# A change to a kernel

A Trainium2 kernel in raw Bass. Each change is traced through the code before it is run; then its result is given, and at the end why.

## The inputs

From the reference program:

~~~python
D_MODEL = 1024
BATCH = 1
SEQ = 512
DEPTH = 1
CHUNK = 64
HEAD_DIM = 64
N_HEADS_A = 8
N_HEADS_B = 8
WIDTH_A = N_HEADS_A * HEAD_DIM
WIDTH_B = N_HEADS_B * HEAD_DIM
Q_BLOCK = 128
LEFT_CHUNKS = 8
BAND_CHUNKS = LEFT_CHUNKS + 1
BAND = BAND_CHUNKS * CHUNK
REL_CLIP = 128
N_REL = 2 * REL_CLIP + 1
D_FF = 2816
EPS = 1e-6
N_MOD = 9
FORGET_BIAS_CENTER = 3.0
NEG_INF = -1e30
IN_SIZES = (WIDTH_A, WIDTH_A, WIDTH_A, N_HEADS_A, WIDTH_B, WIDTH_B, WIDTH_B, D_MODEL, D_MODEL)
IN_COLS = sum(IN_SIZES)
kernel_name = "hybrid_fox_chunkrel_macaron_block"
_drawn_inputs = setup_inputs
def setup_inputs(seed: int = 0) -> dict:
    key = jax.random.key(seed)
    ks = jax.random.split(key, 24)
    nrm = lambda k, shape, s: jax.random.normal(k, shape, jnp.float32) * s
    L, D = DEPTH, D_MODEL
    return {
        "x": nrm(ks[0], (BATCH, SEQ, D), 1.0),
        "c": nrm(ks[1], (BATCH, D), 1.0),
        "ada_w": nrm(ks[2], (L, D, N_MOD * D), 0.5 * D ** -0.5),
        "ada_b": nrm(ks[3], (L, N_MOD * D), 0.02),
        "norm_ffn1": 1.0 + nrm(ks[4], (L, D), 0.05),
        "ffn1_w_gate": nrm(ks[5], (L, D, D_FF), D ** -0.5),
        "ffn1_w_up": nrm(ks[6], (L, D, D_FF), D ** -0.5),
        "ffn1_w_down": nrm(ks[7], (L, D_FF, D), D_FF ** -0.5),
        "norm_mix": 1.0 + nrm(ks[8], (L, D), 0.05),
        "mix_w_in": nrm(ks[9], (L, D, IN_COLS), D ** -0.5),
        "forget_b": FORGET_BIAS_CENTER + nrm(ks[10], (L, N_HEADS_A), 0.1),
        "branch_gate_b": nrm(ks[11], (L, 2 * D), 0.02),
        "rel_bias": nrm(ks[12], (L, N_HEADS_B, N_REL), 0.5),
        "branch_w_a": nrm(ks[13], (L, WIDTH_A, D), WIDTH_A ** -0.5),
        "branch_w_b": nrm(ks[14], (L, WIDTH_B, D), WIDTH_B ** -0.5),
        "mix_w_out": nrm(ks[15], (L, D, D), D ** -0.5),
        "norm_ffn2": 1.0 + nrm(ks[16], (L, D), 0.05),
        "ffn2_w_gate": nrm(ks[17], (L, D, D_FF), D ** -0.5),
        "ffn2_w_up": nrm(ks[18], (L, D, D_FF), D ** -0.5),
        "ffn2_w_down": nrm(ks[19], (L, D_FF, D), D_FF ** -0.5),
        "final_norm": 1.0 + nrm(ks[20], (D,), 0.05),
    }
def setup_inputs(seed=0):
    import zlib
    import numpy as np
    out = dict(_drawn_inputs(seed))
    spreads = {}
    factors = {'ada_b': 4.029,
     'norm_ffn1': 7.643,
     'norm_mix': 8.0,
     'forget_b': 64.0,
     'branch_gate_b': 50.826,
     'rel_bias': 5.314,
     'norm_ffn2': 7.763}
    for name, (base, spread) in spreads.items():
        noise = np.random.default_rng([zlib.crc32(name.encode()), seed]).standard_normal(out[name].shape)
        drawn = base * np.exp(spread * noise) if base else spread * noise
        out[name] = __import__('jax').numpy.asarray(drawn.astype(out[name].dtype))
    for name, factor in factors.items():
        out[name] = (out[name] * factor).astype(out[name].dtype)
    return out
~~~

## The kernel

This version passes the check below. Parts that the changes do not touch are left out, as marked.

~~~python
from contextlib import ExitStack
import concourse.bass as bass
from concourse import mybir
ALU = mybir.AluOpType
ACT = mybir.ActivationFunctionType
F32 = mybir.dt.float32
F32R = mybir.dt.float32r
BF16 = mybir.dt.bfloat16
ds = bass.ds
P = 128
EPS = 1e-6
NEG_INF = -1e30
BIG = 3.0e38
def hybrid_block(nc, x, c, ada_w, ada_b, norm_ffn1, ffn1_w_gate, ffn1_w_up, ffn1_w_down,
                 norm_mix, mix_w_in, forget_b, branch_gate_b, rel_bias, branch_w_a, branch_w_b,
                 mix_w_out, norm_ffn2, ffn2_w_gate, ffn2_w_up, ffn2_w_down, final_norm, out):
    _, SEQ, D = x.shape
    DT = D // P
    TT = SEQ // P
    FF = ffn1_w_gate.shape[2]
    FT = FF // P
    HA = forget_b.shape[1]
    HB, N_REL = rel_bias.shape[1:]
    DH = 64
    WA, WB = HA * DH, HB * DH
    PAIRS = WA // P
    REL_CLIP = (N_REL - 1) // 2
    SCALE = DH ** -0.5
    N_MOD = ada_b.shape[1] // D
    UT = 8
    FREE = 2
    START = 1
    Y_START = START + 2
    assert SEQ == 512 and DT == 8 and FT == 22 and WA == WB == 512 and REL_CLIP == 128
    PARTS = [(0, 8), (8, 8), (16, 6)]
    U_GU1 = 0
    U_DN1 = U_GU1 + 2 * FT
    U_FA = U_DN1 + 3 * DT
    U_MIX = [U_FA + 1, 0]
    U_BR = [U_MIX[0] + 5 * PAIRS, 0]
    U_MIX[1] = U_BR[0] + DT // 2
    U_BR[1] = U_MIX[1] + 5 * PAIRS
    U_OUT = U_BR[1] + DT // 2
    U_GU2 = U_OUT + DT
    U_DN2 = U_GU2 + 2 * FT
    U_END = U_DN2 + 3 * DT
    OFF_A = (0, WA, 2 * WA)
    OFF_F = 3 * WA
    OFF_B = (3 * WA + HA, 3 * WA + HA + WB, 3 * WA + HA + 2 * WB)
    OFF_G = 3 * WA + HA + 3 * WB
    QKV_OFF = (OFF_A, OFF_B)
    T_ORDER = (3, 2, 0, 1)
    T_OFF = {3: 0, 2: 512, 0: 896, 1: 1024}
    J_PIECES = ((0,), (1, 3, 2))
    PIECE_COLS = (slice(0, 512), slice(512, 1280))
    J_OFF = {0: 0, 1: 512, 3: 896, 2: 1024}
    CW = 1280
    C_N1, C_NM, C_N2, C_AB, C_GB = 0, DT, 2 * DT, 3 * DT, 3 * DT + N_MOD * DT
    C_NF = C_GB + 2 * DT
    N_PRM = C_NF + DT
    M_SH = (0, 3 * DT, 6 * DT)
    M_SC = (DT, 4 * DT, 7 * DT)
    M_G = (2 * DT, 5 * DT, 8 * DT)
    ADA0, ADA1, ADA2 = 4, FT // 2, DT // 2
    AC, AC2 = 512, 384
    ROWS_V = (5, 5, 6, 6)
    N_LAST = ADA2 * AC2 // P
    assert (ADA0 + ADA1) * AC + ADA2 * AC2 == N_MOD * D
    ctx = ExitStack()
    with ctx:
        def sb(name, shape, dt=F32, stack=ctx):
            return stack.enter_context(nc.sbuf_tensor(name, shape, dt))
        def sem(name):
            return ctx.enter_context(nc.semaphore(name))
# ... lines 75 to 104 left out
            adas = sb("adas", [P, ADA0, DT, AC], stack=at_start)
            adasc = sb("adasc", [P, ADA0, AC], stack=at_start)
        in_ffn = ExitStack()
        with in_ffn:
            actH = sb("actH", [P, FT, SEQ], F32R, stack=in_ffn)
            actL = sb("actL", [P, FT, SEQ], F32R, stack=in_ffn)
            sg = sb("sg", [P, 2, SEQ], stack=in_ffn)
            pr = sb("pr", [P, 2, SEQ], stack=in_ffn)
            adaw = sb("adaw", [P, 2, DT // 2, AC], stack=in_ffn)
            adac = sb("adac", [P, AC], stack=in_ffn)
            adacH = sb("adacH", [P, AC], F32R, stack=in_ffn)
            adacL = sb("adacL", [P, AC], F32R, stack=in_ffn)
            adac2 = sb("adac2", [P, ADA2, AC2], stack=in_ffn)
        in_mix = ExitStack()
        with in_mix:
            gbuf = sb("gbuf", [P, DT, SEQ], stack=in_mix)
            oH = sb("oH", [P, PAIRS, SEQ], F32R, stack=in_mix)
            oL = sb("oL", [P, PAIRS, SEQ], F32R, stack=in_mix)
            ymix = sb("ymix", [P, DT, SEQ], stack=in_mix)
            prob = sb("prob", [P, 2, CW], stack=in_mix)
            ptH = sb("ptH", [P, CW], F32R, stack=in_mix)
            ptL = sb("ptL", [P, CW], F32R, stack=in_mix)
            qHH = sb("qHH", [P, 2, SEQ], F32R, stack=in_mix)
            kHL = sb("kHL", [P, 2, SEQ], F32R, stack=in_mix)
            qL = sb("qL", [P, SEQ], F32R, stack=in_mix)
            vT = sb("vT", [P, SEQ], stack=in_mix)
            vHL = sb("vHL", [P, 2, TT, P], F32R, stack=in_mix)
            osum = sb("osum", [P, SEQ], stack=in_mix)
            bias = sb("bias", [P, 2, SEQ], stack=in_mix)
            negmax = sb("negmax", [P, 2, TT], stack=in_mix)
            spare = sb("spare", [P, 2 * TT], stack=in_mix)
            rowsum = sb("rowsum", [P, 2, TT], stack=in_mix)
            rinv = sb("rinv", [P, 2, TT], stack=in_mix)
            fgate = sb("fgate", [HA, 6, SEQ], stack=in_mix)
            rel = sb("rel", [HB, N_REL], stack=in_mix)
            relx = sb("relx", [HB, SEQ + P], stack=in_mix)
        modrow = tmp[0:1, 0, :]
        modrows = prm_in[0:ADA1 * AC // P, :]
        xg = adaw[:, :, :, :].rearrange("p a b n -> p (a b) n")
        at_end = ExitStack()
        with at_end:
            y = sb("y", [P, TT, D], stack=at_end)
        bank = ctx.enter_context(nc.psum_tensor("bank", [P, 8, SEQ], F32))
        B_ADA, B_BC, B_SSQ, B_FA = 4, 4, 7, 7
        B_LAST = 5
        B_ADA_START = (3, 5, 6, 7)
        Y_BANK = ((0, 1, 2, 3), (4, 5, 6, 0))
        S_BANK = (2, 5)
        mod_d = nc.dram_tensor("mod_d", [1, ADA1 * AC], F32, kind="Internal").ap()
        negF_d = nc.dram_tensor("negF_d", [HA, SEQ], F32, kind="Internal").ap()
        relx_d = nc.dram_tensor("relx_d", [HB, SEQ + P], F32, kind="Internal").ap()
        relb_d = nc.dram_tensor("relb_d", [HB, P, SEQ], F32, kind="Internal").ap()
# ... lines 157 to 193 left out
        diag_done = sem("diag_done")
        bc_done = sem("bc_done")
        tmp_done = sem("tmp_done")
        hH_done = sem("hH_done")
        hL_done = sem("hL_done")
        ssq_ps = sem("ssq_ps")
        silu_done = [[sem(f"silu{n}_{j}") for j in range(2)] for n in range(2)]
        prod_done = [[sem(f"prod{n}_{j}") for j in range(2)] for n in range(2)]
        actH_done = [sem(f"actH_done{n}") for n in range(2)]
        actL_done = [sem(f"actL_done{n}") for n in range(2)]
        x_done = [[sem(f"x_done{n}_{j}") for j in range(2)] for n in range(3)]
        sq_done = [sem(f"sq_done{n}") for n in range(3)]
        ssqa_done = [sem(f"ssqa_done{n}") for n in range(3)]
        d_free = [sem(f"d_free{b}") for b in range(2)]
        fa_sem = sem("fa_sem")
        fa_act = sem("fa_act")
        negF_done = sem("negF_done")
        negF_out = sem("negF_out")
        rel_in = sem("rel_in")
        relx_done = sem("relx_done")
        relx_out = sem("relx_out")
        relb_out = sem("relb_out")
        bias_in = sem("bias_in")
        qhi = sem("qhi")
        v_copied = sem("v_copied")
        v_turned = sem("v_turned")
        vhi = sem("vhi")
        s_done = sem("s_done")
        biased = sem("biased")
        exp_done = sem("exp_done")
        rinv_done = sem("rinv_done")
        p_ready = sem("p_ready")
        p_turned = sem("p_turned")
        pthi = sem("pthi")
        pt_ready = sem("pt_ready")
        pv_done = sem("pv_done")
        olo_part = [sem(f"olo_part{h}") for h in range(2)]
        o_summed = [sem(f"o_summed{h}") for h in range(2)]
        ohi = [sem(f"ohi{h}") for h in range(2)]
        o_ready = [sem(f"o_ready{h}") for h in range(2)]
        gates_done = sem("gates_done")
        y_done = sem("y_done")
        yadd_done = sem("yadd_done")
        yhi = sem("yhi")
        yH_ready = sem("yH_ready")
        xg_done = sem("xg_done")
        yt_done = [sem(f"yt_done{e}") for e in range(2)]
        y_ready = [sem(f"y_ready{e}") for e in range(2)]
        out_sent = sem("out_sent")
        def head_rows(h):
            return slice(DH * h, DH * h + DH)
        def turned_v(h):
            return bank[:, 1, :].rearrange("p (a b) -> p a b", a=TT)[:, :, head_rows(h)]
        def f32(ap):
            return ap.bitcast(F32)
        def landed(base, stride, i, k):
            return 16 * ((base + k) // 2 + 1) + i * (8 * stride)
        def tiles_of(w, cols, n=UT, k0=0):
            return w.rearrange("a (k p) n -> p (a k) n", p=P)[:, k0:k0 + n, cols]
        def sp_load(sp, base, stride, i, k, src):
            s = (base + k) % 2
            n, w = src.shape[1], src.shape[2]
            sp.wait_ge(lo_done, base + k - 1 + FREE + i * stride)
            sp.dma_start(raw[s][:, :n * w].rearrange("p (k n) -> p k n", k=n), src).then_inc(raw_in[s], 16)
        def sp_ada(sp, done, i, q, col, width):
            sp.wait_ge(adaw_used[q], done + i + START)
            src = ada_w.rearrange("a (p k) n -> p (a k) n", k=DT)[:, 4 * q:4 * q + 4, ds(col, width)]
            sp.dma_start(adaw[:, q, :, :width], src).then_inc(adaw_in[q], 16)
        def sp_ffn(sp, w_gate, w_up, w_down, u_gu, u_dn, ada):
            def gate_up(i, k0):
                for k in range(k0, 4):
                    w = (w_gate, w_up)[k % 2]
                    sp_load(sp, u_gu, 4, i, k, tiles_of(w, ds(i * 2 * P + (k // 2) * P, P)))
                    if ada and k >= 2:
                        sp_ada(sp, 0, i, k - 2, i * AC + ADA0 * AC, AC)
            if ada:
# ... lines 270 to 272 left out
            with sp.Fori(0, DT // 2) as i:
                for k in range(6):
                    k0, n = PARTS[k % 3]
                    sp_load(sp, u_dn, 6, i, k, tiles_of(w_down, ds(i * 2 * P + (k // 3) * P, P), n, k0))
                    if ada and k < 2:
                        sp_ada(sp, ADA1, i, k, i * AC2 + (ADA0 + ADA1) * AC, AC2)
        def sp_pairs(sp, br):
            offs = QKV_OFF[br]
            with sp.Fori(0, PAIRS // 2) as i:
                for pp in range(2):
                    for k in range(5):
                        if k < 3:
                            cols = ds(i * 2 * P + offs[k] + pp * P, P)
                        else:
                            cols = ds(i * 4 * P + OFF_G + br * D + (2 * pp + k - 3) * P, P)
                        sp_load(sp, U_MIX[br], 10, i, 5 * pp + k, tiles_of(mix_w_in, cols))
        def sp_branch(sp, br):
            w = (branch_w_a, branch_w_b)[br]
            with sp.Fori(0, DT // 4) as i:
                for k in range(2):
                    sp_load(sp, U_BR[br], 2, i, k, tiles_of(w, ds(i * 4 * P + k * 2 * P, 2 * P), 4))
        def load_first_block(eng, b):
            for q in range(2):
                for m in range(2):
                    cols = slice(m * D + b * (AC // 2), m * D + (b + 1) * (AC // 2))
                    eng.dma_start(adas[:, b, 4 * q:4 * q + 4, m * (AC // 2):(m + 1) * (AC // 2)],
                                  ada_w.rearrange("a (p k) n -> p (a k) n", k=DT)[:, 4 * q:4 * q + 4, cols]
                                  ).then_inc(adas_in[b][q], 16)
        block = ctx.enter_context(nc.Block())
        @block.sync
        def _(sp):
# ... lines 304 to 316 left out
            load_first_block(sp, 3)
            sp_ffn(sp, ffn1_w_gate, ffn1_w_up, ffn1_w_down, U_GU1, U_DN1, True)
            sp_load(sp, U_FA, 0, 0, 0, tiles_of(mix_w_in, slice(OFF_F, OFF_F + P)))
            sp_pairs(sp, 0)
# ... lines 321 to 323 left out
            with sp.Fori(0, DT // 2) as i:
                for k in range(2):
                    sp_load(sp, U_OUT, 2, i, k, tiles_of(mix_w_out, ds(i * 2 * P + k * P, P)))
            sp_ffn(sp, ffn2_w_gate, ffn2_w_up, ffn2_w_down, U_GU2, U_DN2, False)
            for t in range(TT):
                for e in range(2):
                    sp.wait_ge(y_ready[e], t + 1)
                    cols = slice(e * SEQ, (e + 1) * SEQ)
                    sp.dma_start(out[0, t * P:(t + 1) * P, cols], y[:, t, cols]).then_inc(out_sent, 16)
            sp.wait_ge(out_sent, 16 * 2 * TT)
        @block.gpsimd
        def _(pool):
            pool.wait_ge(consts_v, 5)
            nc.gpsimd.affine_select(out=ident[:, :], in_=ident[:, :], compare_op=ALU.not_equal, fill=1.0, base=0,
                                    pattern=[[-1, P]], channel_multiplier=1).then_inc(ident_made, 1)
            nc.gpsimd.affine_select(out=mask[0][:, :], in_=mask[0][:, :], compare_op=ALU.is_ge, fill=NEG_INF, base=0,
                                    pattern=[[-1, P]], channel_multiplier=1).then_inc(masks_made, 1)
            def pair_biases(br):
                pool.wait_ge((negF_out, relb_out)[br], 16)
                with pool.Fori(0, PAIRS) as i:
                    pool.wait_ge(biased, i * 8 + 8 * PAIRS * br + START)
                    if br == 0:
                        src = negF_d[ds(i * 2, 2), :].partition_broadcast(P)
                    else:
                        src = relb_d.rearrange("h p s -> p h s")[:, ds(i * 2, 2), :]
                    pool.dma_start(bias[:, :, :], src).then_inc(bias_in, 16)
            for n in range(4):
                pool.wait_ge(ms_done, n + 1)
                nc.gpsimd.tensor_tensor(nrm[:, 1, :], nrm[:, 0, :], mhalf[:, :], ALU.pow).then_inc(pow_done, 1)
                if n == 0:
                    with pool.Fori(0, ADA1) as i:
                        pool.wait_ge(mod_done, i + 1 + START)
                        pool.dma_start(mod_d[:, ds(i * AC, AC)], modrow).then_inc(modrow_out, 16)
                    pool.wait_ge(modrow_out, 16 * ADA1)
                    pool.dma_start(modrows, mod_d.rearrange("a (r n) -> (a r) n", n=P)).then_inc(modrows_in, 16)
                if n == 1:
                    pool.wait_ge(unit_done, U_FA)
                    pool.dma_start(rel[:, :], rel_bias[0, :, :]).then_inc(rel_in, 16)
                    pool.wait_ge(negF_done, 1)
                    pool.dma_start(negF_d, fgate[:, 5, :]).then_inc(negF_out, 16)
                    pair_biases(0)
                    pool.wait_ge(relx_done, 2)
                    pool.dma_start(relx_d, relx[:, :]).then_inc(relx_out, 16)
                    pool.wait_ge(relx_out, 16)
                    pool.dma_start(relb_d, bass.AP(relx_d.tensor, P, [[SEQ + P, HB], [-1, P], [1, SEQ]])).then_inc(relb_out, 16)
                    pair_biases(1)
        @block.scalar
        def _(act):
            def wait_apart(s, v):
                act.wait_ge(s, v)
            def prep(base, stride, i, k, n=UT):
                u = base + k
                if u >= U_END:
                    return
                s = u % 2
                act.wait_ge(raw_in[s], landed(base, stride, i, k))
                if u >= 2:
                    act.wait_ge(unit_done, u - 1 + i * stride)
                nc.scalar.activation(wH[s][:, :n * P], raw[s][:, :n * P], ACT.Copy).then_inc(hi_done, 1)
            def normed(n):
                for d in range(DT):
                    act.wait_ge(tmp_done, n * DT + d + 1)
                    nc.scalar.activation(hH[:, d, :], tmp[:, d % 2, :], ACT.Identity,
                                         bias=mod[:, M_SH[n] + d:M_SH[n] + d + 1]).then_inc(hH_done, 1)
            def gate_up(n, u0, ada):
                with act.Fori(0, FT // 2) as i:
                    for k in range(4):
                        if ada and k == 3:
                            act.wait_ge(ada_step, i * DT + DT)
                            nc.scalar.activation(adacH[:, :], adac[:, :], ACT.Copy).then_inc(ada_hi, 1)
# ... lines 394 to 402 left out
            def squares(m, j, i):
                act.wait_ge(ssqa_done[m], i * 2 + j + START)
                wait_apart(x_done[m][j], i + 1 + START)
                nc.scalar.activation(tmp[:, j:j + 1, :], xT[:, ds(i * 2 + j, 1), :], ACT.Square).then_inc(sq_done[m], 1)
            def down(n, m, u0):
                def body(i):
                    for k in range(6):
                        if not (isinstance(i, int) and n == 1 and k >= 4):
                            prep(u0, 6, i, k + 2, PARTS[(k + 2) % 3][1])
                        if k % 3 == 2:
                            squares(m, k // 3, i)
                            if n == 1:
                                t = ds(i * 2 + k // 3, 1)
                                nc.scalar.activation(xg[:, t, :], xT[:, t, :], ACT.Copy,
                                                     scale=prm[:, ds(i * 2 + (C_NF + k // 3), 1)]).then_inc(xg_done, 1)
# ... lines 418 to 421 left out
            def forget_logs():
                act.wait_ge(fa_act, 2)
                nc.scalar.activation(fgate[:, 2, :], fgate[:, 1, :], ACT.Ln, bias=1.0).then_inc(fa_act, 1)
                act.wait_ge(fa_act, 3)
                nc.scalar.activation(fgate[:, 4, :], fgate[:, 2, :], ACT.Exp, scale=-1.0).then_inc(fa_act, 1)
            def pairs(br):
                u0 = U_MIX[br]
                def body(i, first=False):
                    for pp in range(2):
                        g = i * 2 + (4 * br + pp)
                        k0 = 5 * pp
                        for k, dst, sc in ((0, qHH, SCALE), (1, kHL, 1.0)):
                            prep(u0, 10, i, k0 + k + 2)
                            act.wait_ge(s_done, g * 8 + START)
                            act.wait_ge(unit_done, i * 10 + u0 + k0 + k + 1)
                            for other in range(2 - k):
                                for h in range(2):
                                    nc.scalar.activation(dst[head_rows(h ^ other), h, :], bank[head_rows(h), k, :], ACT.Copy,
                                                         scale=sc).then_inc(qhi, 1)
                            if first and pp == k == 0:
                                forget_logs()
                        act.wait_ge(unit_done, i * 10 + u0 + k0 + 3)
                        nc.scalar.activation(vT[:, :], bank[:, 0, :], ACT.Copy).then_inc(v_copied, 1)
                        prep(u0, 10, i, k0 + 4)
                        for h in range(2):
# ... lines 447 to 452 left out
                            if h == 0:
                                act.wait_ge(v_turned, g + 1)
                                for e in range(2):
                                    nc.scalar.activation(vHL[:, e, :, head_rows(e)], turned_v(e), ACT.Copy).then_inc(vhi, 1)
                        def gate(n):
                            wait_apart(unit_done, i * 10 + u0 + k0 + 4 + n)
                            col = i * 4 + C_GB + br * DT + 2 * pp + n
                            nc.scalar.activation(gbuf[:, ds(i * 4 + 2 * pp + n, 1), :], bank[:, n:n + 1, :], ACT.Identity,
                                                 bias=prm[:, ds(col, 1)]).then_inc(d_free[n], 1)
                        def turned_hi(h):
                            act.wait_ge(pv_done, g * 2 + h + START)
                            for n, cols in enumerate(PIECE_COLS):
                                act.wait_ge(p_turned, g * 4 + (2 * h + n + 1))
                                sbk = S_BANK[h]
                                nc.scalar.activation(ptH[:, cols], bank[:, sbk:sbk + 3, :].rearrange("p a b -> p (a b)")[:, cols],
                                                     ACT.Copy).then_inc(pthi, 1)
                        def out_part(h):
                            act.wait_ge(o_ready[h], g + START)
                            act.wait_ge(pv_done, g * 2 + h + 1 + START)
                            nc.scalar.activation(osum[head_rows(h), :], bank[head_rows(1 - h), S_BANK[h], :],
                                                 ACT.Copy).then_inc(olo_part[h], 1)
                        def out_hi(h):
                            wait_apart(o_summed[h], g + 1)
                            nc.scalar.activation(oH[head_rows(h), ds(i * 2 + pp, 1), :],
                                                 osum[head_rows(h), :].rearrange("p (a n) -> p a n", a=1), ACT.Copy).then_inc(ohi[h], 1)
                        turned_hi(0)
                        prep(u0, 10, i, k0 + 5)
# ... lines 480 to 493 left out
            def branch(br):
                act.wait_ge(d_free[0], 1 + 3 * PAIRS * (br + 1))
                act.wait_ge(d_free[1], 5 * PAIRS * (br + 1) + START)
                for d in range(DT):
                    nc.scalar.activation(gbuf[:, d, :], gbuf[:, d, :], ACT.Sigmoid).then_inc(gates_done, 1)
                with act.Fori(0, DT // 4) as i:
                    for k in range(2):
                        prep(U_BR[br], 2, i, k + 2)
                        if br == 1:
                            for e in range(2):
                                t = ds(i * 4 + 2 * k + e, 1)
                                wait_apart(yadd_done, i * 4 + (2 * k + e + 1))
                                nc.scalar.activation(hH[:, t, :], ymix[:, t, :], ACT.Copy).then_inc(yhi, 1)
# ... lines 507 to 550 left out
        def _(dve):
            V = nc.vector
            def wait_apart(s, v, at):
                dve.wait_ge(s, v)
                V.memset(at, 0.0)
            def prep(base, stride, i, k, n=UT):
                u = base + k
                if u >= U_END:
                    return
                s = u % 2
                dve.wait_ge(hi_done, u + 1 + i * stride)
                V.tensor_tensor(wL[s][:, :n * P], raw[s][:, :n * P], f32(wH[s][:, :n * P]), ALU.subtract).then_inc(lo_done, 1)
# ... lines 563 to 577 left out
            def ada_row(i):
                dve.wait_ge(ada_sum, i + 1)
                if not isinstance(i, int):
                    dve.wait_ge(modrow_out, i * 16)
                V.tensor_copy(modrow, bank[0:1, B_ADA, :]).then_inc(mod_done, 1)
# ... lines 583 to 626 left out
            def first_rows(b):
                for k in range(ROWS_V[b]):
                    if k % 4 == 0:
                        dve.wait_ge(adas_in[b][k // 4], 32)
                    if k == 0:
                        ins = V.tensor_scalar(adasc[:, b, :], adas[:, b, 0, :], csilu[:, 0:1], None, ALU.mult)
                    else:
                        dve.wait_ge(adas_step, sum(ROWS_V[:b]) + k)
                        ins = V.scalar_tensor_tensor(out=adasc[:, b, :], in0=adas[:, b, k, :], scalar=csilu[:, k:k + 1],
                                                     in1=adasc[:, b, :], op0=ALU.mult, op1=ALU.add)
                    ins.then_inc(adas_step, 1)
            def first_columns(b):
                def pick(t, c0, stride):
                    return t[:, c0:c0 + 2 * stride].rearrange("p (a d) -> p a d", a=2)
# ... lines 641 to 653 left out
            def scale_columns(n, g_col):
                V.scalar_tensor_tensor(out=gs[:, n, :], in0=mod[:, M_SC[n]:M_SC[n] + DT], scalar=1.0,
                                       in1=prm[:, g_col:g_col + DT], op0=ALU.add, op1=ALU.mult).then_inc(gs_done, 1)
            def gate_up(n, u0, ada):
                def body(i):
                    for k in range(4):
                        j = k // 2
                        if ada and k == 3:
                            dve.wait_ge(ada_hi, i + 1)
                            V.tensor_tensor(adacL[:, :], adac[:, :], f32(adacH[:, :]), ALU.subtract).then_inc(ada_lo, 1)
# ... lines 664 to 669 left out
                        if k % 2:
                            dve.wait_ge(actH_done[n], i * 2 + j + 1)
                            V.tensor_tensor(actL[:, ds(i * 2 + j, 1), :], pr[:, j:j + 1, :], f32(actH[:, ds(i * 2 + j, 1), :]),
                                            ALU.subtract).then_inc(actL_done[n], 1)
                        if ada and k < 3:
                            ada_rows(0, i, (range(4), range(4, 7), range(7, 8))[k], AC,
                                     adac[:, :].rearrange("p (a n) -> p a n", a=1))
                        if ada and k == 3:
                            ada_row(i)
                if ada:
# ... lines 680 to 682 left out
            def residual(m, j, i, b, u):
                dve.wait_ge(unit_done, u)
                V.scalar_tensor_tensor(out=xT[:, ds(i * 2 + j, 1), :], in0=bank[:, b:b + 1, :],
                                       scalar=gres[:, m, ds(i * 2 + j, 1)], in1=xT[:, ds(i * 2 + j, 1), :],
                                       op0=ALU.mult, op1=ALU.add).then_inc(x_done[m][j], 1)
            def add_squares(m, j, i):
                dve.wait_ge(sq_done[m], i * 2 + j + 1)
                dve.wait_ge(ssqa_done[m], i * 2 + j + START)
                V.tensor_tensor(ssqa[:, :], ssqa[:, :], tmp[:, j, :], ALU.add).then_inc(ssqa_done[m], 1)
            def down(n, m, u0, ada):
                def columns():
                    c0, c1 = ADA0 * AC // P, (ADA0 + ADA1) * AC // P
                    dve.wait_ge(ada_sum, ADA1 + 1)
                    V.tensor_tensor(mod[:, c0:c1], bank[:, B_ADA, 0:c1 - c0], prm[:, C_AB + c0:C_AB + c1], ALU.add).then_inc(mod_done, 1)
                    dve.wait_ge(mod_done, ADA1 + 1 + START)
                    V.tensor_scalar(gres[:, 0, :], mod[:, M_G[0]:M_G[0] + DT], 0.5, None, ALU.mult).then_inc(cols_done, 1)
                    scale_columns(1, C_NM)
                    V.tensor_copy(gres[:, 1, :], mod[:, M_G[1]:M_G[1] + DT]).then_inc(cols_done, 1)
                    dve.wait_ge(cols_done, 3)
                def body(i):
                    for k in range(6):
                        if ada and isinstance(i, int) and k == 2:
                            columns()
                        if k % 3 == 2:
                            residual(m, k // 3, i, 5 + k // 3, i * 6 + u0 + k + 1)
                        if not (isinstance(i, int) and n == 1 and k >= 4):
                            prep(u0, 6, i, k + 2, PARTS[(k + 2) % 3][1])
                        if k % 3 == 2:
                            add_squares(m, k // 3, i)
                        if ada and k in (1, 3):
                            ada_rows(ADA1, i, range(4 * (k // 2), 4 * (k // 2) + 4), AC2, adac2[:, ds(i, 1), :])
                if ada:
                    body(0)
                with dve.Fori(int(ada), DT // 2 - n) as i:
                    body(i)
                if n == 1:
                    body(DT // 2 - 1)
            def forget_sums():
                z = fgate
                dve.wait_ge(fa_act, 3)
                dve.wait_ge(d_free[0], 3)
                dve.wait_ge(fa_sem, 3)
                V.tensor_tensor(z[:, 0, :], z[:, 2, :], z[:, 3, :], ALU.add).then_inc(fa_sem, 1)
                dve.wait_ge(fa_act, 4)
                V.tensor_tensor(z[:, 5, :], z[:, 5, :], z[:, 4, :], ALU.mult).then_inc(fa_sem, 1)
                dve.wait_ge(fa_sem, 5)
                V.tensor_tensor(z[:, 0, :], z[:, 0, :], z[:, 5, :], ALU.add).then_inc(fa_sem, 1)
                dve.wait_ge(fa_sem, 6)
                V.tensor_tensor_scan(z[:, 5, :], ones[0:HA, 0:1].to_broadcast([HA, SEQ]), z[:, 0, :], 0.0,
                                     ALU.mult, ALU.add).then_inc(negF_done, 1)
            def pairs(br):
                u0 = U_MIX[br]
                def body(i, first=False):
                    for pp in range(2):
                        g = i * 2 + (4 * br + pp)
                        k0 = 5 * pp
                        prep(u0, 10, i, k0 + 2)
                        for h in range(2):
                            dve.wait_ge(qhi, g * 6 + 4)
                            V.scalar_tensor_tensor(out=qL[head_rows(h), :], in0=bank[head_rows(h), 0, :], scalar=SCALE,
                                                   in1=f32(qHH[head_rows(h), h, :]), op0=ALU.mult, op1=ALU.subtract).then_inc(d_free[0], 1)
                        if first and pp == 0:
                            forget_sums()
                        for h in range(2):
                            dve.wait_ge(qhi, g * 6 + 5 + h)
                            V.tensor_tensor(kHL[head_rows(1 - h), h, :], bank[head_rows(h), 1, :], f32(kHL[head_rows(h), h, :]),
                                            ALU.subtract).then_inc(d_free[1], 1)
                        prep(u0, 10, i, k0 + 3)
                        prep(u0, 10, i, k0 + 4)
                        def biased_scores(h):
                            for n, t in enumerate(T_ORDER):
                                w = P * (t + 1)
                                b0 = (0, SEQ - w)[br]
                                if n == 0:
                                    dve.wait_ge(bias_in, g * 16 + 16)
                                wait_apart(s_done, g * 8 + (h + (1, 5, 5, 7)[n]) + START, spare[:, 4 * h + n:4 * h + n + 1])
                                V.tensor_tensor_reduce(
                                    out=prob[:, h, T_OFF[t]:T_OFF[t] + w],
                                    in0=bank[:, S_BANK[h]:S_BANK[h] + 3, :].rearrange("p a b -> p (a b)")[:, T_OFF[t]:T_OFF[t] + w],
                                    in1=bias[:, h, b0:b0 + w], scale=-1.0, scalar=BIG, op0=ALU.add, op1=ALU.min,
                                    accum_out=negmax[:, h, t:t + 1]).then_inc(biased, 1)
                        def normalised(h):
                            dve.wait_ge(exp_done, g * 8 + (4 * h + 4))
                            V.reciprocal(rinv[:, h, :], rowsum[:, h, :]).then_inc(rinv_done, 1)
                            dve.wait_ge(rinv_done, g * 2 + h + 1)
                            for n, t in enumerate(T_ORDER):
                                a = prob[:, h, T_OFF[t]:T_OFF[t] + P * (t + 1)]
                                V.tensor_scalar(a, a, rinv[:, h, t:t + 1], None, ALU.mult).then_inc(p_ready, 1)
                        def turned_lo(h):
                            for n, cols in enumerate(PIECE_COLS):
                                dve.wait_ge(pthi, g * 4 + (2 * h + n + 1))
                                V.tensor_tensor(ptL[:, cols], bank[:, S_BANK[h]:S_BANK[h] + 3, :].rearrange("p a b -> p (a b)")[:, cols],
                                                f32(ptH[:, cols]), ALU.subtract).then_inc(pt_ready, 1)
                        def out_sum(h):
                            rows = head_rows(h)
                            dve.wait_ge(olo_part[h], g + 1)
                            V.tensor_tensor(osum[rows, :], bank[rows, S_BANK[h], :], osum[rows, :], ALU.add).then_inc(o_summed[h], 1)
                        def out_lo(h):
                            rows = head_rows(h)
                            dve.wait_ge(ohi[h], g + 1)
                            V.tensor_tensor(oL[rows, ds(i * 2 + pp, 1), :], osum[rows, :].rearrange("p (a n) -> p a n", a=1),
                                            f32(oH[rows, ds(i * 2 + pp, 1), :]), ALU.subtract).then_inc(o_ready[h], 1)
                        biased_scores(0)
                        biased_scores(1)
                        normalised(0)
                        dve.wait_ge(vhi, g * 2 + 2)
                        for e in range(2):
                            V.tensor_tensor(vHL[:, e, :, head_rows(1 - e)], turned_v(e), f32(vHL[:, e, :, head_rows(e)]),
                                            ALU.subtract).then_inc(d_free[1], 1)
                        normalised(1)
# ... lines 793 to 800 left out
                if br == 0:
                    body(0, True)
                with dve.Fori(1 - br, PAIRS // 2) as i:
                    body(i)
            def branch(br):
                u0 = U_BR[br]
                with dve.Fori(0, DT // 4) as i:
                    for k in range(2):
                        dve.wait_ge(unit_done, i * 2 + u0 + k + 1)
                        for e in range(2):
                            t = ds(i * 4 + 2 * k + e, 1)
                            dve.wait_ge(gates_done, i * 4 + (DT * br + 2 * k + e + 1))
                            if br == 0:
                                V.tensor_tensor(ymix[:, t, :], bank[:, 2 + 2 * k + e:3 + 2 * k + e, :], gbuf[:, t, :],
                                                ALU.mult).then_inc(y_done, 1)
                            else:
                                V.tensor_tensor(gbuf[:, t, :], bank[:, 2 + 2 * k + e:3 + 2 * k + e, :], gbuf[:, t, :],
                                                ALU.mult).then_inc(y_done, 1)
                        if br == 1:
                            for e in range(2):
                                t = ds(i * 4 + 2 * k + e, 1)
                                dve.wait_ge(y_done, i * 4 + DT + 2 * k + e + 1 + Y_START)
                                V.tensor_tensor(ymix[:, t, :], ymix[:, t, :], gbuf[:, t, :], ALU.add).then_inc(yadd_done, 1)
                        prep(u0, 2, i, k + 2)
                        if br == 1:
                            for e in range(2):
                                t = ds(i * 4 + 2 * k + e, 1)
                                dve.wait_ge(yhi, i * 4 + (2 * k + e + 1))
                                V.tensor_tensor(hL[:, t, :], ymix[:, t, :], f32(hH[:, t, :]), ALU.subtract).then_inc(yH_ready, 1)
            dve.sem_inc(lo_done, FREE)
            for first in (prod_done[0] + prod_done[1] + [mod_done] + x_done[0] + x_done[1] + x_done[2]
                          + actL_done + ssqa_done + [biased, d_free[1]] + o_ready):
                dve.sem_inc(first, START)
            dve.sem_inc(y_done, Y_START)
            V.memset(ident[:, :], 0.0).then_inc(consts_v, 1)
# ... lines 836 to 851 left out
            normed(0)
            gate_up(0, U_GU1, True)
            V.memset(ssqa[:, :], 0.0).then_inc(cols_done, 1)
            down(0, 0, U_DN1, True)
            normed(1)
            dve.wait_ge(ada_sum, ADA1 + 2)
# ... lines 858 to 892 left out
        def _(pe):
            T = nc.tensor
            def three(o, a, b, start, stop):
                T.matmul(o, a[0], b[0], start=start, stop=False)
                T.matmul(o, a[0], b[1], start=False, stop=False)
                return T.matmul(o, a[1], b[0], start=False, stop=stop)
            def tile(s, k):
                return wH[s][:, k * P:(k + 1) * P], wL[s][:, k * P:(k + 1) * P]
            def dense(u, s, o, rhs, ks, first, last, at=0):
                if at == 0:
                    pe.wait_ge(lo_done, u + 1 + FREE)
                for n, k in enumerate(ks):
                    ins = three(o, tile(s, at + n), (rhs[0][:, k, :], rhs[1][:, k, :]), first and n == 0,
                                last and n == len(ks) - 1)
                return ins
            h = (hH, hL)
            a = (actH, actL)
            o_ = (oH, oL)
            def h_unit(u, s, o, ks=range(DT)):
                return dense(u, s, o, h, ks, ks[0] == 0, ks[-1] == DT - 1, ks[0])
            def first_parts(b):
                for q in range(2):
                    pe.wait_ge(adas_in[b][q], 32)
                for n in range(AC // P):
                    for r in range(ROWS_V[b], DT):
                        T.matmul(bank[:, B_ADA_START[b], 4 + n:5 + n], adas[:, b, r, n * P:(n + 1) * P],
                                 csilu[:, r:r + 1], start=r == ROWS_V[b], stop=r == DT - 1)
            def first_sums(b):
                pe.wait_ge(adas_step, sum(ROWS_V[:b + 1]))
                for n in range(AC // P):
                    ins = T.matmul(bank[:, B_ADA_START[b], n:n + 1], adasc[:, b, n * P:(n + 1) * P], ones[:, 0:1],
                                   start=True, stop=True)
                ins.then_inc(adas_sum, 1)
            def two_units(u, banks, ready):
                LAG = 3
                for k in range(DT + LAG):
                    if ready == 0 and k in (2, 4):
                        first_parts(k // 2 + 1)
                        first_sums(k // 2 + 1)
                    for n in range(2):
                        t = k - n * LAG
                        if 0 <= t < DT:
                            if t == 0:
                                pe.wait_ge(lo_done, u + n + 1 + FREE)
                            if n == 0:
                                pe.wait_ge(hL_done, ready + t + 1)
                            ins = three(bank[:, banks[n], :], tile((u + n) % 2, t), (hH[:, t, :], hL[:, t, :]), t == 0, t == DT - 1)
                            if t == DT - 1:
                                ins.then_inc(unit_done, 1)
            def ada_sums(i):
                pe.wait_ge(ada_lo, i + 1)
                pe.wait_ge(mod_done, i + START)
                T.matmul(bank[0:1, B_ADA, :], onesr[:, 0:1], adacH[:, :], start=True, stop=False)
                T.matmul(bank[0:1, B_ADA, :], onesr[:, 0:1], adacL[:, :], start=False, stop=True).then_inc(ada_sum, 1)
            def last_sums(cols):
                pe.wait_ge(ada_step, DT * (ADA1 + ADA2))
                for n in cols:
                    b, e = n // (AC2 // P), n % (AC2 // P)
                    ins = T.matmul(bank[:, B_LAST, n:n + 1], adac2[:, b, e * P:(e + 1) * P], ones[:, 0:1], start=True, stop=True)
                return ins
            def token_squares(m):
                pe.wait_ge(ssqa_done[m], DT + START)
                for t in range(TT):
                    ins = T.matmul(bank[:, B_SSQ, t:t + 1], ssqa[:, t * P:(t + 1) * P], ones[:, 0:1], start=True, stop=True)
                ins.then_inc(ssq_ps, 1)
            def spread(n):
                pe.wait_ge(diag_done, n + 1)
                for t in range(TT):
                    ins = T.matmul(bank[:, B_BC, t * P:(t + 1) * P], ones[:, :], diag[:, t, :], start=True, stop=True)
                ins.then_inc(bc_done, 1)
            def gate_up(n, u0, ready, ada):
                def body(i, k0):
                    for k in range(k0, 4):
                        pe.wait_ge((silu_done, prod_done)[k % 2][n][k // 2], i + START)
                        h_unit(i * 4 + u0 + k, (u0 + k) % 2, bank[:, k, :]).then_inc(unit_done, 1)
                    if ada:
                        ada_sums(i)
                two_units(u0, (0, 1), ready)
                body(0, 2)
                with pe.Fori(1, FT // 2) as i:
                    body(i, 0)
            def down(n, m, u0, ada):
                def body(i):
                    for k in range(6):
# ... lines 977 to 987 left out
                        ins.then_inc(unit_done, 1)
                        if ada and isinstance(i, int) and k == 1:
                            pe.wait_ge(modrows_in, 16)
                            pe.wait_ge(mod_done, ADA1 + START)
# ... lines 992 to 995 left out
                with pe.Fori(int(ada), DT // 2) as i:
                    body(i)
            def pairs(br):
                u0 = U_MIX[br]
                def body(i, q_made=False):
                    for pp in range(2):
                        g = i * 2 + (4 * br + pp)
                        k0 = 5 * pp
                        def unit(k, b, ks=range(DT)):
                            return h_unit(i * 10 + u0 + k0 + k, (u0 + k0 + k) % 2, bank[:, b, :], ks)
                        def flat(hh):
                            return bank[:, S_BANK[hh]:S_BANK[hh] + 3, :].rearrange("p a b -> p (a b)")
                        def scores():
                            for hh in range(2):
                                pe.wait_ge(o_ready[hh], g + START)
                            for t in T_ORDER:
                                w = P * (t + 1)
                                cols = slice(t * P, (t + 1) * P)
                                for hh in range(2):
                                    o = flat(hh)[:, T_OFF[t]:T_OFF[t] + w]
                                    T.matmul(o, qHH[:, hh, cols], kHL[:, hh, :w], start=True, stop=False)
                                    T.matmul(o[:, w - P:], identb[:, :], mask[br][:, :], start=False, stop=False)
                                for hh in range(2):
                                    o = flat(hh)[:, T_OFF[t]:T_OFF[t] + w]
                                    T.matmul(o, qL[head_rows(hh), cols], kHL[head_rows(hh), hh, :w], start=False, stop=True).then_inc(s_done, 1)
                        def turn(hh):
                            pe.wait_ge(p_ready, g * 8 + (4 * hh + 4))
                            for piece in J_PIECES:
                                for j in piece:
                                    for t in range(j, TT):
                                        ins = T.transpose(flat(hh)[:, J_OFF[j] + (t - j) * P:J_OFF[j] + (t - j + 1) * P],
                                                          prob[:, hh, T_OFF[t] + j * P:T_OFF[t] + (j + 1) * P], ident[:, :])
                                ins.then_inc(p_turned, 1)
                        def values(hh):
                            pe.wait_ge(d_free[1], g * 5 + 4 + START)
                            for j in range(TT):
                                if j < 2:
                                    pe.wait_ge(pt_ready, g * 4 + (2 * hh + j + 1))
                                w = SEQ - j * P
                                o = bank[:, S_BANK[hh], j * P:SEQ]
                                pt = slice(J_OFF[j], J_OFF[j] + w)
                                T.matmul(o, vHL[:, hh, j, :], ptH[:, pt], start=j == 0, stop=False)
                                ins = T.matmul(o, vHL[:, hh, j, :], ptL[:, pt], start=False, stop=j == TT - 1)
                            ins.then_inc(pv_done, 1)
                        if not (q_made and pp == 0):
                            pe.wait_ge(d_free[0], g * 3 + 1)
                            unit(0, 0).then_inc(unit_done, 1)
                        pe.wait_ge(d_free[1], g * 5 + START)
                        unit(1, 1).then_inc(unit_done, 1)
# ... lines 1045 to 1062 left out
                if br == 0:
                    body(0, True)
                with pe.Fori(1 - br, PAIRS // 2) as i:
                    body(i)
            def branch(br):
                u0 = U_BR[br]
                for hh in range(2):
                    pe.wait_ge(o_ready[hh], PAIRS * (br + 1) - hh + START)
                with pe.Fori(0, DT // 4) as i:
                    for k in range(2):
                        s = (u0 + k) % 2
                        pe.wait_ge(y_done, i * 4 + (br * DT - 2 + 2 * k) + Y_START)
                        pe.wait_ge(lo_done, i * 2 + u0 + k + 1 + FREE)
                        for q, e in [(q, e) for q in range(PAIRS) for e in range(2)]:
                            if k == e == 0 and q == PAIRS - 1:
                                pe.wait_ge(o_ready[1], PAIRS * (br + 1) + START)
                            cols = slice((q * 2 + e) * P, (q * 2 + e + 1) * P)
                            ins = three(bank[:, 2 + 2 * k + e, :], (wH[s][:, cols], wL[s][:, cols]),
                                        (oH[:, q, :], oL[:, q, :]), q == 0, q == PAIRS - 1)
                        ins.then_inc(unit_done, 1)
            for first in (s_done, pv_done):
                pe.sem_inc(first, START)
            pe.wait_ge(ident_made, 1)
            pe.wait_ge(prm_loaded, 16 * 6)
            T.transpose(bank[:, 0, :N_PRM], prm_in[:N_PRM, :], ident[:N_PRM, :N_PRM]).then_inc(prm_T, 1)
            pe.wait_ge(c_act, 1)
            first_parts(0)
            first_sums(0)
            for t in range(TT):
                pe.wait_ge(x_in[t], 16)
            for d in range(DT):
                if d >= 2:
                    pe.wait_ge(xt_done, d - 1)
                for t in range(TT):
                    ins = T.transpose(bank[:, 1 + d % 2, t * P:(t + 1) * P], xin[:, t, d * P:(d + 1) * P], ident[:, :])
                ins.then_inc(xt_psum, 1)
            first_parts(1)
            spread(0)
            pe.wait_ge(onesr_made, 1)
            first_sums(1)
            gate_up(0, U_GU1, 0, True)
            down(0, 0, U_DN1, True)
            last_sums(range(0, 8))
            token_squares(0)
            last_sums(range(8, N_LAST)).then_inc(ada_sum, 1)
            spread(1)
            two_units(U_FA, (B_FA, 0), DT)
            pe.wait_ge(identb_made, 1)
            pe.wait_ge(masks_made, 2)
            pairs(0)
            branch(0)
            pairs(1)
            branch(1)
            with pe.Fori(0, DT // 2) as i:
                for k in range(2):
                    pe.wait_ge(x_done[1][k], i + START)
                    if k == 0:
                        pe.wait_ge(lo_done, i * 2 + U_OUT + k + 1 + FREE)
                        for q in range(DT):
                            pe.wait_ge(yH_ready, q + 1)
                            ins = three(bank[:, k, :], tile((U_OUT + k) % 2, q), (hH[:, q, :], hL[:, q, :]),
                                        q == 0, q == DT - 1)
                    else:
                        ins = h_unit(i * 2 + U_OUT + k, (U_OUT + k) % 2, bank[:, k, :])
                    ins.then_inc(unit_done, 1)
            token_squares(1)
            spread(2)
            gate_up(1, U_GU2, 2 * DT, False)
            down(1, 2, U_DN2, False)
            def turned_out(e, t):
                for q in range(4):
                    ins = T.transpose(bank[:, Y_BANK[e][t], q * P:(q + 1) * P], xg[:, 4 * e + q, t * P:(t + 1) * P], ident[:, :])
                ins.then_inc(yt_done[e], 1)
            pe.wait_ge(xg_done, 4)
# ... lines 1137 to 1144 left out
_INS = ['x', 'c', 'ada_w', 'ada_b', 'norm_ffn1', 'ffn1_w_gate', 'ffn1_w_up', 'ffn1_w_down', 'norm_mix', 'mix_w_in',
        'forget_b', 'branch_gate_b', 'rel_bias', 'branch_w_a', 'branch_w_b', 'mix_w_out', 'norm_ffn2', 'ffn2_w_gate',
        'ffn2_w_up', 'ffn2_w_down', 'final_norm']
_OUTS = [((1, 512, 1024), 'float32')]
def kernel(**inputs):
# ... lines 1150 to 1152 left out
    from concourse.bass_utils import run_bass_kernel_spmd as _run
    nc = _bacc.Bacc("TRN2", target_bir_lowering=False, num_devices=1)
    arrays, args = {}, []
    for name in _INS:
        a = _np.ascontiguousarray(inputs[name])
        arrays[f"in_{name}_dram"] = a
        args.append(nc.dram_tensor(f"in_{name}_dram", a.shape, _mybir.dt.from_np(a.dtype), kind="ExternalInput").ap())
    for i, (shape, dtype) in enumerate(_OUTS):
        dt = _mybir.dt.from_np(_np.dtype(dtype))
        args.append(nc.dram_tensor(f"out_{i}_dram", shape, dt, kind="ExternalOutput").ap())
# ... lines 1163 to 1166 left out
~~~

## The check

Each version is built for the chip and then run in the instruction-level simulator with its race detector on. The run must end, and the outputs must be finite and agree with the reference within bounds. A version can fail by a data race, a semaphore race, a deadlock, NaN or inf, wrong values, a read of memory that it has not written, or a refusal by the build. The simulator fills memory that was never written with NaN and refuses most reads of bytes that still belong to an earlier tile.

## Change 1, to the kernel above

~~~diff
--- before.py
+++ after.py
@@ -126,7 +126,7 @@
             ptL = sb("ptL", [P, CW], F32R, stack=in_mix)
             qHH = sb("qHH", [P, 2, SEQ], F32R, stack=in_mix)
             kHL = sb("kHL", [P, 2, SEQ], F32R, stack=in_mix)
-            qL = sb("qL", [P, SEQ], F32R, stack=in_mix)
+            qL = sb("qL", [P, 2, SEQ], F32R, stack=in_mix)
             vT = sb("vT", [P, SEQ], stack=in_mix)
             vHL = sb("vHL", [P, 2, TT, P], F32R, stack=in_mix)
             osum = sb("osum", [P, SEQ], stack=in_mix)
@@ -215,6 +215,7 @@
         relb_out = sem("relb_out")
         bias_in = sem("bias_in")
         qhi = sem("qhi")
+        qL_zeroed = sem("qL_zeroed")
         v_copied = sem("v_copied")
         v_turned = sem("v_turned")
         vhi = sem("vhi")
@@ -358,6 +359,8 @@
                     pool.dma_start(modrows, mod_d.rearrange("a (r n) -> (a r) n", n=P)).then_inc(modrows_in, 16)
                 if n == 1:
                     pool.wait_ge(unit_done, U_FA)
+                    for h in range(2):
+                        nc.gpsimd.memset(qL[head_rows(1 - h), h, :], 0.0).then_inc(qL_zeroed, 1)
                     pool.dma_start(rel[:, :], rel_bias[0, :, :]).then_inc(rel_in, 16)
                     pool.wait_ge(negF_done, 1)
                     pool.dma_start(negF_d, fgate[:, 5, :]).then_inc(negF_out, 16)
@@ -739,7 +742,7 @@
                         prep(u0, 10, i, k0 + 2)
                         for h in range(2):
                             dve.wait_ge(qhi, g * 6 + 4)
-                            V.scalar_tensor_tensor(out=qL[head_rows(h), :], in0=bank[head_rows(h), 0, :], scalar=SCALE,
+                            V.scalar_tensor_tensor(out=qL[head_rows(h), h, :], in0=bank[head_rows(h), 0, :], scalar=SCALE,
                                                    in1=f32(qHH[head_rows(h), h, :]), op0=ALU.mult, op1=ALU.subtract).then_inc(d_free[0], 1)
                         if first and pp == 0:
                             forget_sums()
@@ -1017,7 +1020,7 @@
                                     T.matmul(o[:, w - P:], identb[:, :], mask[br][:, :], start=False, stop=False)
                                 for hh in range(2):
                                     o = flat(hh)[:, T_OFF[t]:T_OFF[t] + w]
-                                    T.matmul(o, qL[head_rows(hh), cols], kHL[head_rows(hh), hh, :w], start=False, stop=True).then_inc(s_done, 1)
+                                    T.matmul(o, qL[:, hh, cols], kHL[:, hh, :w], start=False, stop=True).then_inc(s_done, 1)
                         def turn(hh):
                             pe.wait_ge(p_ready, g * 8 + (4 * hh + 4))
                             for piece in J_PIECES:
@@ -1109,6 +1112,7 @@
             two_units(U_FA, (B_FA, 0), DT)
             pe.wait_ge(identb_made, 1)
             pe.wait_ge(masks_made, 2)
+            pe.wait_ge(qL_zeroed, 2)
             pairs(0)
             branch(0)
             pairs(1)
~~~

### Trace

1. Hunks in order.
- `qL` grows from `[P, SEQ]` to `[P, 2, SEQ]`, 2048 to 4096 bytes per partition; every `in_mix` buffer after it moves up 2048 bytes.
- New semaphore `qL_zeroed`.
- Pool, under `n == 1`: two memsets of `qL[head_rows(1 - h), h, :]`, each adding 1.
- DVE writes `qL[head_rows(h), h, :]`.
- The last score matmul contracts all 128 rows of `qL[:, hh, cols]` and `kHL[:, hh, :w]`, into banks 2-4 or 5-7.
- PE waits `qL_zeroed` >= 2 before `pairs(0)`.

2. Is the arithmetic unchanged? For hh=0, ACT puts k high in rows 0-63 of `kHL[:, 0]`, and DVE puts k low in rows 64-127. `qL[:, 0]` has q low in rows 0-63 and zeros in rows 64-127. The product is qlow·khigh + 0·klow. For hh=1, DVE writes q low to rows 64-127 of slot 1, and the h=1 memset covers rows 0-63. The added term is zero times a finite value, so the sum is the former one.

3. Are all new bytes written before the first read? Slot 0 rows 64-127 come from memset h=0, slot 1 rows 0-63 from memset h=1. Both increments are completion increments, and the PE waits for 2. Nothing in the mix phase overwrites those quarters: the DVE writes the other two. They hold through g=0..7.

4. Can DVE overwrite q low while PE reads it? For g=1 the write waits `qhi >= 10`. ACT made those high parts only after `s_done >= 8 + START`, meaning all eight final matmuls of g=0. For g=7 the wait is `s_done >= 56 + START`. At g=0 the initial START opens it. The wait that holds PE until q low is ready lies in the omitted part of `body`; the diff leaves it alone and `d_free[0]` still counts two increments per g. The k-low rows are already read by the first matmul of each score, so their readiness cannot be newer than that read. Their rewrite waits `qhi`, again behind `s_done`.

5. Does the early memset hit live FFN memory? Counting both regions from one base, `qL` occupies 77824-81920. `actL` occupies 45056-90112, so they overlap. Pool first waits `unit_done >= U_FA`; U_FA=44+24=68, so all down units that read `actL` have completed. DVE's actL writes precede those reads. This closes the overlap.

6. Do the shifts create a new overlap? New offsets: `vT` 81920, `vHL` 83968, `osum` 88064, `bias` 90112, `fgate` 94336-106624, `rel` 106624, `relx` ending near 110212. `adaw` is 98304-114688, its second half from 106496. `rel` now falls in that second half. Could the unit count pass before DVE's last `ada_rows`? Yes, because that call follows the prep of the last unit. However, pool also waited `ms_done >= 2` on the second norm. PE runs `last_sums`, which waits `ada_step >= 120`, before `token_squares(0)`, which feeds that norm through the omitted `rstd`. Thus the adaw reads are finished. `adac2` starts at 120832 and is untouched.

7. On the way into FFN2, `sg` at 90112-94208 covers `bias`, and `pr` covers the small statistics and the start of `fgate`. Their last reads precede the branch products and output units. `xg` covers `fgate`, `rel` and `relx` only in the second `down`; `relx_out` was waited for long before. The FFN region ends at 126976, above 110212, so the peak does not grow.

8. Can the new wait block for ever? Pool's `pow` for n=1 precedes the memsets, so normalisation proceeds. Unit 67, the last before U_FA, is earlier on PE than the wait. Pool's memsets need nothing from `pairs`. The semaphore has one incrementer engine, one waiter and a final value of 2, so no other increment can meet it.

9. Are the operands legal? Pool writes SBUF at start partitions 64 and 0, with no PSUM. The matmul has 128 rows and at most 512 columns, within a bank: starts 0, 512, 896 and 1024 with widths 512, 384, 128 and 256. The first group matmul has the same shape. The memset destination is float32r; the Trainium skill does not say whether memset takes that dtype. Zero is exact in any rounding, and no printed line forbids it, though this remains the one unproved point.

10. Weighing: no ordering or value fault was found. The riskiest new access is the PE read of the zero half, closed by `pe.wait_ge(qL_zeroed, 2)`; the memset over `actL` is closed by `pool.wait_ge(unit_done, U_FA)`. The forecast is a pass, with a build refusal of the float32r memset as the residual risk.

Verdict before the run: it passes the check (chance of passing: 81 in 100).

### Result

The version was refused by the build.

~~~text
AssertionError: memset: ap has dtype dt.float32r, which MEMSET cannot write (the compiler back end fails NEFF generation with NCC_IXCG864, an ISA check); memset a float32 bitcast of the access pattern instead, ap.bitcast(dt.float32), which fills it with the constant's float32 bits (a float32r matmul truncates the low 12 mantissa bits of whatever the tile holds)
  line 1167, in kernel: hybrid_block(nc, *args)
  line 335, in hybrid_block: @block.gpsimd
  line 363, in _: nc.gpsimd.memset(qL[head_rows(1 - h), h, :], 0.0).then_inc(qL_zeroed, 1)
~~~

## Trying a fix

Step 9 of the trace left this open as its unproved point: the float32r destination of the memset. The message settles it: MEMSET cannot write dt.float32r, raised at line 363, the new memset of `qL[head_rows(1 - h), h, :]`. A float32 view from the printed helper `f32` must be the destination; `qL` has to stay F32R for the matmul.

~~~diff
--- before.py
+++ after.py
@@ -361,5 +361,5 @@
                     pool.wait_ge(unit_done, U_FA)
                     for h in range(2):
-                        nc.gpsimd.memset(qL[head_rows(1 - h), h, :], 0.0).then_inc(qL_zeroed, 1)
+                        nc.gpsimd.memset(f32(qL[head_rows(1 - h), h, :]), 0.0).then_inc(qL_zeroed, 1)
                     pool.dma_start(rel[:, :], rel_bias[0, :, :]).then_inc(rel_in, 16)
                     pool.wait_ge(negF_done, 1)
~~~

`f32` bitcasts the same bytes to float32, which the message itself recommends, and zero has no low mantissa bits to lose. Ordering, counts and space stay as they were: `qL_zeroed` still reaches 2. The remaining risk is a race the refusal hid: the memset over `actL`, or `rel` moved into the second half of `adaw`, whose ordering rests partly on left-out lines. A pass is likelier than not. Chance of passing: 77 in 100.

The patched version failed with a data race.

~~~text
RaceCondition: Serialization hazard (Pool instruction with Q7 core 4 writing SBUF partitions 64-79 then Pool instruction with Q7 core 0 writing SBUF partitions 64-79): the earlier instruction is Pool instruction #21 and engine Pool is only synchronized with Pool instructions through #8 when the current instruction issues; two Q7 cores both reading, or both writing, the same 16 SBUF partitions at the same time can corrupt data and hang the Pool engine (seen on trn2 hardware). Make the Pool engine wait for the earlier instruction's completion before it issues the current one.
Earlier instruction:
I-627 :  PL TensorTensor wait:S[ms_done]>=2 out=[dt.float32@nrm_set+4:[[20, 128], [1, 4]]] in=[dt.float32@nrm_set:[[20, 128], [1, 4]], dt.float32@mhalf_set:[[4, 128], [1, 4]]] op=AluOpType.pow  update:S[pow_done]++1
Current instruction:
[cut]
~~~

### A second try, on top of the first

The first cause held: the float32 view passed the build, and a fault behind the refusal now shows. Pool instruction #21 is the n=1 `pow`, on 128 partitions, so core 4 writes partitions 64-79. The h=0 memset starts at partition 64; cores count from there, so core 0 writes 64-79. The current instruction's text is cut, but only this memset fits. Nothing makes Pool wait for `pow_done`: `unit_done` only counts PE's units, and Pool is synchronized through #8. A wait for `pow_done` >= 2 supplies the missing edge. The same slip faces the next `pow`, n=2, whose core 4 returns to 64-79 after the memset; Pool's own wait for `qL_zeroed` >= 2 closes that directly. The two memsets cover disjoint halves, so no wait is needed between them.

~~~diff
--- before.py
+++ after.py
@@ -360,6 +360,8 @@
                 if n == 1:
                     pool.wait_ge(unit_done, U_FA)
+                    pool.wait_ge(pow_done, n + 1)
                     for h in range(2):
                         nc.gpsimd.memset(f32(qL[head_rows(1 - h), h, :]), 0.0).then_inc(qL_zeroed, 1)
+                    pool.wait_ge(qL_zeroed, 2)
                     pool.dma_start(rel[:, :], rel_bias[0, :, :]).then_inc(rel_in, 16)
                     pool.wait_ge(negF_done, 1)
~~~

Pool issues the memsets only after both counted `pow` instructions complete, and the later `pow` only after both memsets. Neither wait can block: each counts earlier Pool instructions that have already issued. Later `pow_done` increments follow the new wait on Pool, and `qL_zeroed` ends at 2, so no uncounted increment races. A hidden race at the shifted `rel`, or over `actL`, remains possible through left-out lines, but the printed waits speak for a pass. Chance of passing: 85 in 100.

The patched version passed the check.

The pass bears out the float32 view and the wait for `pow_done` together; neither wait was tested alone, and the patched version was not run on a chip. The first wait cures the core hazard. "The same slip faces the next `pow`" is false: `pair_biases` already waits for `biased`, behind `s_done` and PE's wait for `qL_zeroed`. The second wait is needless order, holding the `rel` load behind the memsets. The first try placed the hidden race over `actL` or at `rel`; the passing run shows none at either.

## Why change 1 failed

Two rules decide the case. MEMSET has no float32r output, a limit that the builder enforces as the instruction is created, before waits or values count. The second rule was hidden behind that refusal: a Pool compute instruction counts its Q7 cores from the operand's start partition, so two of them with different starts can put two cores on the same 16 partitions. As the Trainium skill's page on the GPSIMD engine explains, consecutive Pool instructions are no barrier between cores; a completion wait is.

Before the change, `qL` held only rows that `V.scalar_tensor_tensor` writes on DVE, and the printed memsets fill `ident`, `ssqa` and `spare`, not an F32R tile. Pool's printed compute instructions had no operand of the `head_rows` kind, and the `pow` has the same operands each time, so successive ones keep each core on its own partitions.

On a chip. The build refuses this version, so no program exists and nothing reaches a chip.

The trace in hindsight. Step 9 reached the right operand and rightly left it as "the one unproved point". Neither "no printed line forbids it" nor "Zero is exact in any rounding" is evidence of legality, yet step 10 kept the refusal only as a residual risk and forecast a pass. Exactness is a matter of value, while the refusal is about the instruction's output dtype. A bare memset destination on an `F32R` tile, beside a helper `f32(ap)`, flagged an untested operand form, though the rule itself needed knowledge of the builder.

The same step noted "start partitions 64 and 0" and read them for legality alone. Set against the full-height `pow` just before, they show that the Q7 cores shift. Step 10, with "no ordering or value fault was found", therefore missed an ordering fault: the unguarded access was the memset after the `pow`, not the PE read that it called the riskiest. The first run could not show this, since the build stopped before any ordering was checked.

Step 4's count for `d_free[0]` is wrong: the two q-low writes add 2 per g, but `gate(0)` adds a third through `d_free[n]`, which is why PE waits `g * 3 + 1`. The change alters none of these increments, so the slip does not bear on the result. Step 2's algebra holds, and the patched version's pass agrees with the zero-padding scheme.

To carry over. When a change adds a memset on a float32r tile, check the destination dtype as MEMSET sees it, apart from whether the constant is exact, and look for a float32 bitcast. When a Pool compute instruction has an operand with another start partition than one of an earlier Pool instruction, count the Q7 cores of both on the partitions that they share. Where these differ and both instructions read, or both write, those partitions, look for an explicit drain or a wait, direct or through another engine, that puts the later issue after the earlier one's completion, before adding one.
